# A change to a kernel

A Trainium2 kernel in Tile. Each change is traced through the code before it is run; then its result is given, and at the end why.

## The inputs

From the reference program:

~~~python
D_MODEL = 1024
BATCH = 1
SEQ = 512
DEPTH = 2
N_EVEN = (DEPTH + 1) // 2
N_ODD = DEPTH // 2
M_WIDTH = D_MODEL // 2
M_HEADS = 4
M_HEAD_DIM = M_WIDTH // M_HEADS
M_CONV = 4
QKV_BLOCK = 4
M_CHUNK = 64
S_WIDTH = D_MODEL // 2
S_GROUP = 16
S_GROUPS = S_WIDTH // S_GROUP
S_STATE = 64
DT_MIN = 1e-3
DT_MAX = 1e-1
IN_EVEN = 2 * M_WIDTH + S_WIDTH
MIX_EVEN = M_WIDTH + S_WIDTH
H_EXPAND = 128
H_HEADS = D_MODEL // H_EXPAND
H_WIDTH = H_HEADS * H_EXPAND
H_CHUNK = 64
IN_ODD = 4 * H_WIDTH
D_FF = -(-8 * D_MODEL // (3 * 256)) * 256
EPS = 1e-6
GRID_W = 64
CHUNK = 128
Q_BLOCK = 128
N_HEADS = 8
N_KV_HEADS = 2
HEAD_DIM = 64
GQA_GROUP = N_HEADS // N_KV_HEADS
ATTN_WIDTH = N_HEADS * HEAD_DIM
KV_WIDTH = N_KV_HEADS * HEAD_DIM
SG_HEADS = 8
SG_HEAD_DIM = 64
SG_WIDTH = SG_HEADS * SG_HEAD_DIM
MIX_WIDTH = ATTN_WIDTH + SG_WIDTH
IN_WIDTH = ATTN_WIDTH + 2 * KV_WIDTH + 2 * SG_WIDTH
D_FF_2 = 2816
CONV_W = 3
ROPE_THETA = 10000.0
_drawn_inputs = setup_inputs
def setup_inputs(seed=0):
    out = dict(first_inputs(seed))
    for name, value in second_inputs(seed + 1).items():
        if name != "x":
            out[name + "_2"] = value
    return out
def setup_inputs(seed=0):
    import zlib
    import numpy as np
    out = dict(_drawn_inputs(seed))
    spreads = {}
    factors = {'ab_conv_b': 3.871,
     'ab_a_re': 8.0,
     'ab_b_glu': 8.0,
     'c_lb_raw': 7.497,
     'q_norm_g_2': 7.096,
     'k_norm_g_2': 7.112,
     'sg_norm_g_2': 6.507,
     'sg_b_2': 3.343,
     'conv_b_2': 5.971}
    for name, (base, spread) in spreads.items():
        noise = np.random.default_rng([zlib.crc32(name.encode()), seed]).standard_normal(out[name].shape)
        drawn = base * np.exp(spread * noise) if base else spread * noise
        out[name] = __import__('jax').numpy.asarray(drawn.astype(out[name].dtype))
    for name, factor in factors.items():
        out[name] = (out[name] * factor).astype(out[name].dtype)
    return out
~~~

## The kernel

This version passes the check below. Parts that the changes do not touch are left out, as marked.

~~~python
from contextlib import ExitStack, nullcontext
import numpy as np
import concourse.bass as bass
import concourse.tile as tile
from concourse import mybir
from concourse._compat import with_exitstack
F32 = mybir.dt.float32
F32R = mybir.dt.float32r
AF = mybir.ActivationFunctionType
ALU = mybir.AluOpType
AX = mybir.AxisListType
PSUM = bass.MemoryType.PSUM
L = 512
D = 1024
KD = 8
# ... lines 16 to 19 left out
def _constants():
# ... lines 21 to 28 left out
    inv = 1.0 / (10000.0 ** (np.arange(0, 32, 2, dtype=np.float32) / np.float32(32.0)))
# ... lines 30 to 34 left out
    for nm, a in (("cos", cos), ("sin", sin)):
        parts[nm] = a.reshape(NT, 128, 64).transpose(1, 0, 2).reshape(128, NT * 64).astype(np.float32)
    off, cols = {}, 0
    for nm, a in parts.items():
# ... lines 39 to 96 left out
        for nm, a in v:
# ... lines 98 to 101 left out
def tile_blocks(ctx: ExitStack, tc: tile.TileContext, A: dict, P: dict, off: dict, cst: bass.AP, out: bass.AP, phases=None, taps=None):
    nc = tc.nc
    V, S, G, T, Q = nc.vector, nc.scalar, nc.gpsimd, nc.tensor, nc.sync
# ... lines 105 to 111 left out
    def act(out, in_, func=AF.Copy, scale=1.0, bias=None, accum=None):
        kw = {}
        if bias is not None:
            kw["bias"] = bias
        if accum is not None:
            kw["accum_out"] = accum
        S.activation(out=out, in_=in_, func=func, scale=scale, **kw)
    def tt(out, a, b, op=ALU.mult, eng=None):
        return (eng or V).tensor_tensor(out=out, in0=a, in1=b, op=op)
    def stt(out, a, s, b, op0=ALU.mult, op1=ALU.add):
        return V.scalar_tensor_tensor(out=out, in0=a, scalar=s, in1=b, op0=op0, op1=op1)
    def ts(out, a, s1, op0=ALU.mult, s2=None, op1=None, eng=None):
        kw = {"op1": op1} if op1 is not None else {}
        (eng or V).tensor_scalar(out=out, in0=a, scalar1=s1, scalar2=s2, op0=op0, **kw)
    const = ctx.enter_context(tc.tile_pool(name="const", bufs=1))
    resid = ctx.enter_context(tc.tile_pool(name="resid", bufs=1))
    raw_p = ctx.enter_context(tc.tile_pool(name="raw", bufs=3))
    w_p = ctx.enter_context(tc.tile_pool(name="w", bufs=3))
    ev = ctx.enter_context(tc.tile_pool(name="ev", bufs=2))
    sm = ctx.enter_context(tc.tile_pool(name="sm", bufs=2))
    mm_p = ctx.enter_context(tc.tile_pool(name="mm", bufs=4, space=PSUM))
    aux_p = ctx.enter_context(tc.tile_pool(name="aux", bufs=3, space=PSUM))
# ... lines 134 to 137 left out
    def chain_tile():
        return aux_p.tile([128, 512], F32, tag="chain", name="chain", bufs=1)
    def cpart(nm):
        o, n = _OFF[nm]
# ... lines 142 to 149 left out
        G.tensor_tensor(out=out, in0=in_, in1=mhalf[:, 0:in_.shape[1]], op=ALU.pow)
    vec = const.tile([128, P["vec"].shape[1]], F32, name="vec")
    cols = {}
    for nm, (k, c, n) in off.items():
        if k == "vec":
            cols[nm] = [vec[:, c + i:c + i + 1] for i in range(n)]
    def vpart(nm):
        _, c, n = off[nm]
        return vec[:, c:c + n]
    fetched = {}
    def fetch_w(W, k0, nk, c0, nco):
        n = nk * nco
        raw = raw_p.tile([128, 1024], F32, tag="raw", name="raw")
        Q.dma_start(
            out=raw[:, 0:n].rearrange("p (k m) -> p k m", k=nk),
            in_=W[k0 * 128:(k0 + nk) * 128, c0:c0 + nco].rearrange("(k p) m -> p k m", p=128),
        )
        return raw
    def load_w(W, k0, nk, c0, nco):
        n = nk * nco
        raw = fetched.pop((k0, nk, c0, nco), None) or fetch_w(W, k0, nk, c0, nco)
# ... lines 171 to 173 left out
        tt(wl[:, 0:n], raw[:, 0:n], wh[:, 0:n].bitcast(F32), ALU.subtract)
        return tuple(t[:, 0:n].rearrange("p (k m) -> p k m", k=nk) for t in (wh, wl))
    def split(hi, lo, x, g):
        act(hi, x, scale=g)
        return stt(lo, x, g, hi.bitcast(F32), ALU.mult, ALU.subtract)
    def proj_fm(*a, **kw):
        for _ in proj_steps(*a, **kw):
            pass
    def proj_steps(specs, xh, xl, K, outer_first=True, kfirst=0, first_tile=None):
        groups = []
        i = 0
        while i < len(specs):
            n = 2 if (i == 0 and outer_first) else 1
            groups.append(specs[i:i + n])
            i += n
        for gi, grp in enumerate(groups):
            ps = [[(first_tile if first_tile and gi == 0 else mm_tile)() for _ in range(2)] for _ in grp]
            done = 0
            for k0 in list(range(kfirst, K, 4)) + list(range(0, kfirst, 4)):
                nk = min(4, K - k0)
                ws = [load_w(W, k0, nk, c0, 256) for W, c0, _ in grp]
                if len(grp) > 1:
                    for k in range(nk):
                        for ci, (wh, wl) in enumerate(ws):
# ... lines 198 to 207 left out
            for ci, (_, _, evict) in enumerate(grp):
# ... lines 209 to 211 left out
    def proj_fine(specs, xh, xl, K):
        loads = [(W, k0, min(4, K - k0), c0, 256) for W, c0, _ in specs for k0 in range(0, K, 4)]
        ahead = [load_w(*loads[0])]
        for W, c0, evict in specs:
            ps = [mm_tile() for _ in range(2)]
            for k0 in range(0, K, 4):
                nk = min(4, K - k0)
                loads.pop(0)
                if loads:
                    ahead.append(load_w(*loads[0]))
                wh, wl = ahead.pop(0)
                for m in range(2):
                    for k in range(nk):
                        passes(ps[m], wh, wl, k, m, xh[k0 + k], xl[k0 + k], k0 + k == 0, k0 + k == K - 1)
                        if k0 + k == K - 1:
                            evict(m, ps[m])
                        yield
    def passes(ps, wh, wl, k, m, xh, xl, first, last):
        h, l = wh[:, k, m * 128:(m + 1) * 128], wl[:, k, m * 128:(m + 1) * 128]
        T.matmul(ps, h, xh, start=first, stop=False)
        T.matmul(ps, h, xl, start=False, stop=False)
        T.matmul(ps, l, xh, start=False, stop=last)
    FULL = slice(0, 512)
    HALF = (slice(0, 256), slice(256, 512))
    def halves(loads, fetch, products, after=None, begin=None):
# ... lines 237 to 239 left out
        def run(h):
            order = loads if h == 0 else loads[-3:] + loads[:-3]
            for n, key in enumerate(order):
                ws = get(key)
                if n + 1 < len(order):
                    kept[order[n + 1]] = get(order[n + 1])
                elif h == 1 and after:
                    after()
                if h == 0 and n >= len(order) - 3:
                    held[key] = ws
                yield from products(h, key, ws, order)
# ... lines 251 to 254 left out
    def fm_halves(specs, xh, xl, K, tiles, late=None, **kw):
        loads = [(0, k0) for k0 in range(0, K, 4)] if len(specs) == 1 else TWO
        def products(h, key, ws, order):
            i, k0 = key
            nk = min(4, K - k0)
            mine = [k for c, k in order if c == i]
            for m in range(2):
# ... lines 262 to 265 left out
                if k0 == mine[-1]:
                    if late is None:
                        specs[i][2](m, o, HALF[h], key == order[-1])
                    else:
                        late.append((specs[i][2], m, o, HALF[h]))
# ... lines 271 to 273 left out
    ENGINES = {T.engine}
    def weave(gen, plan):
        for i, _ in enumerate(gen):
            for f in plan.get(i, ()):
                f()
    def proj_last(specs, n, xh, xl, K, b):
        proj_fm(specs[:-n], xh, xl, K, outer_first=False)
        tiles = [[mm_tile() for _ in range(2)] for _ in range(n)][::-1]
        with tc.manual_schedule(engines=ENGINES):
# ... lines 283 to 294 left out
    def proj_first(specs, b):
        tiles = [[mm_tile() for _ in range(2)] for _ in range(2)]
        if b.swap:
            tiles.reverse()
        late = []
        with tc.manual_schedule(engines=ENGINES):
            first, second = fm_halves(specs[:2], b.xh, b.xl, KD, tiles, late, begin=b.begin)
            weave(first, first_plan(b))
            plan = second_plan(b)
            plan[5] = [lambda: flush(late, 4)]
            weave(second, plan)
            flush(late, 4)
        proj_fm(specs[2:], b.xh, b.xl, KD, outer_first=False, first_tile=aux_tile)
    def flush(late, n):
        for f, *a in late[:n]:
            f(*a)
        del late[:n]
    def proj_tm(W, c0, nco, xh, xl, K, evict, b=None):
        if b:
            late = []
            with tc.manual_schedule(engines=ENGINES):
                first, second = tm_halves(W, c0, nco, xh, xl, K, evict, late, begin=b.begin)
                weave(first, first_plan(b))
                plan = second_plan(b)
                plan[3].append(lambda: flush(late, 2))
                weave(second, plan)
                flush(late, 2)
        else:
            ps = [mm_tile() for _ in range(NT)]
            for _ in tm_steps(W, c0, nco, xh, xl, K, ps, range(NT), evict):
                pass
    def tm_halves(W, c0, nco, xh, xl, K, evict, late=None, **kw):
        ps = [mm_tile() for _ in range(NT)]
        step = 1024 // nco
        def products(h, k0, ws, order):
            for tb in (2 * h, 2 * h + 1):
                o = ps[tb][:, 0:nco]
                for k in range(step):
                    tm_passes(o, *ws, k, xh[k0 + k], xl[k0 + k], tb, k0 == order[0] and k == 0, k0 == order[-1] and k == step - 1)
                if k0 == order[-1]:
                    if late is None:
                        evict(tb, o)
                    else:
                        late.append((evict, tb, o))
                yield
        return halves(list(range(0, K, step)), lambda k0: load_w(W, k0, step, c0, nco), products, **kw)
    def tm_fine(W, c0, nco, xh, xl, K, evict):
        ps = [mm_tile() for _ in range(NT)]
        step = 1024 // nco
        ahead = load_w(W, 0, step, c0, nco)
        for k0 in range(0, K, step):
            ws = ahead
            if k0 + step < K:
                ahead = load_w(W, k0 + step, step, c0, nco)
# ... lines 349 to 355 left out
    def fm_pair(specs, xh, xl, halves_k):
        ps = [[mm_tile() for _ in range(2)] for _ in specs]
        loads = [(i, k0) for k0 in halves_k for i in range(2)]
        ahead = [load_w(specs[i][0], k0, 4, specs[i][1], 256) for i, k0 in loads[:2]]
        for n in range(0, len(loads), 2):
            ws, ahead = ahead, []
            for k in range(4):
# ... lines 363 to 368 left out
                if k == 1 and n + 2 < len(loads):
                    ahead.append(load_w(specs[loads[n + 2][0]][0], loads[n + 2][1], 4, specs[loads[n + 2][0]][1], 256))
                if k == 3 and n + 2 < len(loads):
                    ahead.append(load_w(specs[loads[n + 3][0]][0], loads[n + 3][1], 4, specs[loads[n + 3][0]][1], 256))
                yield
    def tm_passes(o, wh, wl, k, xh, xl, tb, first, last):
        sl = slice(tb * 128, (tb + 1) * 128)
        T.matmul(o, xh[:, sl], wh[:, k, :], start=first, stop=False)
        T.matmul(o, xl[:, sl], wh[:, k, :], start=False, stop=False)
        T.matmul(o, xh[:, sl], wl[:, k, :], start=False, stop=last)
    def tm_steps(W, c0, nco, xh, xl, K, ps, tbs, evict):
        step = 1024 // nco
        for k0 in range(0, K, step):
            nk = min(step, K - k0)
            wh, wl = load_w(W, k0, nk, c0, nco)
# ... lines 384 to 393 left out
    def acc_sq(acc, j, src, sl=FULL, last=False):
        if j == 0:
            act(acc[:, sl], src, AF.Square)
        else:
            n = sl.stop - sl.start
            sq = ev.tile([128, 512], F32, tag="sq", name="sq")
            act(sq[:, 0:n], src, AF.Square)
            tt(acc[:, sl], acc[:, sl], sq[:, 0:n], ALU.add, eng=V if last else G)
    def col_stats(acc, n, r=None, tbs=range(NT)):
        ps = aux_tile()
        c = slice(tbs[0], tbs[-1] + 1)
        for tb in tbs:
            T.matmul(ps[:, tb:tb + 1], acc[:, tb * 128:(tb + 1) * 128], ones, start=True, stop=True)
        ms = sm.tile([128, NT], F32, tag="ms", name="ms")
        ts(ms[:, c], ps[:, c], 1.0 / n, ALU.mult, EPS, ALU.add)
        if r is None:
            r = sm.tile([128, NT], F32, tag="rcol", name="rcol")
        pow_mhalf(r[:, c], ms[:, c])
        return r
    def bcast_psum(r, tbs=range(NT)):
        ps = aux_tile()
        for tb in tbs:
            T.matmul(ps[:, tb * 128:(tb + 1) * 128], r[:, tb:tb + 1].to_broadcast([128, 128]), ident, start=True, stop=True)
        return ps
    def bcast_rows(r):
        ps = bcast_psum(r)
        rb = ev.tile([128, 512], F32, tag="rb", name="rb", bufs=1)
        V.tensor_copy(out=rb, in_=ps)
        return rb
    xT = [resid.tile([128, 512], F32, name=f"x{j}") for j in range(KD)]
    def xs_tiles():
        return (
            [resid.tile([128, 512], F32R, tag=f"xh{j}", name=f"xh{j}") for j in range(KD)],
            [resid.tile([128, 512], F32R, tag=f"xl{j}", name=f"xl{j}") for j in range(KD)],
        )
    def acc_tile():
        return ev.tile([128, 512], F32, tag="acc", name="acc", bufs=1)
    def pre_norm(g, update=None):
        xh, xl = xs_tiles()
        acc = acc_tile()
        for j in range(KD):
            src = (update(j) if update else None) or xT[j]
            split(xh[j], xl[j], src, g[j])
            acc_sq(acc, j, src)
        return xh, xl, col_stats(acc, D)
    class Bound:
        def __init__(self, mix, g, gn, rows, first=None):
            self.mix, self.g, self.gn, self.first = mix, g, gn, first
            self.acc = ev.tile([128, 512], F32, tag="accm", name="accm", bufs=1)
            self.accx = acc_tile()
            self.rm = sm.tile([128, NT], F32, tag="rm", name="rm")
            self.r = sm.tile([128, NT], F32, tag="rcol", name="rcol")
            self.rb = ev.tile([128, 512], F32, tag="rb", name="rb", bufs=1) if rows else None
# ... lines 447 to 451 left out
        def evict(self, j):
            def f(m, ps, sl=FULL, late=False):
                with tc.high_priority(400) if late else nullcontext():
                    acc_sq(self.acc, j + m, ps, sl, last=late)
                    act(self.mix[j + m][:, sl], ps, scale=self.g[j + m])
            return f
        def post(self, h):
            with tc.high_priority(400):
                col_stats(self.acc, D, self.rm, (2 * h, 2 * h + 1))
        def rows(self, h):
            ps = bcast_psum(self.rm, (2 * h, 2 * h + 1))
            self.rbm = ev.tile([128, 256], F32, tag="rbm", name="rbm")
            with tc.high_priority(400):
                self.prev = V.tensor_copy(out=self.rbm, in_=ps[:, HALF[h]])
        def update(self, h, lo, hi):
# ... lines 467 to 469 left out
            for j in range(lo, hi):
                with tc.issue_after(self.prev.ins):
                    if j < KD:
                        mix, x = self.mix[j][:, sl], xT[j][:, sl]
# ... lines 474 to 479 left out
                        act(self.xh[j][:, sl], x, scale=self.gn[j])
                    if j >= 2:
                        j -= 2
                        self.prev = stt(self.xl[j][:, sl], xT[j][:, sl], self.gn[j], self.xh[j][:, sl].bitcast(F32), ALU.mult, ALU.subtract)
        def squares(self, h, lo, hi):
            for j in range(lo, hi):
                acc_sq(self.accx, j, xT[j][:, HALF[h]], HALF[h])
        def pre(self, h):
            col_stats(self.accx, D, self.r, (2 * h, 2 * h + 1))
        def pre_rows(self, h):
            if self.rb is not None:
                ps = bcast_psum(self.r, (2 * h, 2 * h + 1))
                V.tensor_copy(out=self.rb[:, HALF[h]], in_=ps[:, HALF[h]])
    def ffn_first(layer, bound, gn, rows, nxt):
        with tc.tile_pool(name=f"ffa{layer}", bufs=1) as gp, tc.tile_pool(name=f"fft{layer}", bufs=2) as tp:
            rb = bound.rb
# ... lines 496 to 498 left out
            def ev1(c):
                def f(m, ps, sl=FULL):
                    t = silu.get(c + m)
                    if t is None:
                        t = silu[c + m] = tp.tile([128, 512], F32, tag="t1", name="t1")
                    tt(t[:, sl], ps, rb[:, sl])
                    act(t[:, sl], t[:, sl], AF.Silu)
                return f
            def ev3(c):
                def f(m, ps, sl=FULL):
                    i = c + m
                    t = tp.tile([128, 512], F32, tag="t3", name="t3")[:, sl]
                    tt(t, ps, rb[:, sl])
                    tt(t, t, silu[i][:, sl])
                    act(gh[i][:, sl], t)
                    tt(gl[i][:, sl], t, gh[i][:, sl].bitcast(F32), ALU.subtract)
# ... lines 515 to 521 left out
            mix += [gp.tile([128, 512], F32, name=f"mix{j}") for j in range(4, KD)]
            bound = Bound(mix, cols["norm_g"][(layer * 4 + 3) * 8:(layer * 4 + 4) * 8], gn, rows, nxt)
            proj_last([(W2, j * 128, bound.evict(j)) for j in range(0, KD, 2)], 1, gh, gl, FF, bound)
        return bound
    def ffn_second(layer, last):
        xh, xl, rcol = pre_norm(cols["ffn_norm_g_2"][layer * 8:(layer + 1) * 8])
        with tc.tile_pool(name=f"fb{layer}", bufs=1) as gp, tc.tile_pool(name=f"fbt{layer}", bufs=2) as tp:
            rb = bcast_rows(rcol)
# ... lines 530 to 538 left out
            def conv(ch, ps):
                buf = cbuf[nxt[0] % len(cbuf)]
                nxt[0] += 1
                tt(buf[:, 1:513], ps, rb)
                w = [cw[(layer * 3 + i) * 44 + ch] for i in range(3)]
                y = tp.tile([128, 512], F32, tag="y", name="y")
                act(y, buf[:, 1:513], AF.Identity, scale=w[1], bias=cb[layer * 44 + ch])
                stt(y, buf[:, 0:512], w[0], y)
                stt(y, buf[:, 2:514], w[2], y)
# ... lines 548 to 555 left out
            def evu(c):
                def f(m, ps):
# ... lines 558 to 561 left out
                    tt(gl[i], y, gh[i].bitcast(F32), ALU.subtract)
                return f
            W = A["w_up_2"][layer]
            specs = []
            for c in range(0, FF, 2):
                specs += [(W, c * 128, evg(c)), (W, (FF + c) * 128, evu(c))]
            proj_fm(specs, xh, xl, KD)
            Wd = A["w_down_2"][layer]
            def add(j):
                def f(m, ps, sl=FULL, _=None):
                    x = xT[j + m][:, sl]
                    tt(x, x, ps, ALU.add)
                    if last:
                        Q.dma_start(out=out[(j + m) * 128:(j + m + 1) * 128, sl], in_=x)
                return f
            specs = [(Wd, j * 128, add(j)) for j in range(0, KD, 2)]
            if not last:
                proj_fm(specs, gh, gl, FF, outer_first=False)
            else:
                proj_fm(specs[:-1], gh, gl, FF, outer_first=False)
                with tc.manual_schedule(engines=ENGINES):
                    for half in fm_halves(specs[-1:], gh, gl, FF, [[mm_tile() for _ in range(2)]]):
                        weave(half, {})
    def mixer_ab(scr_u):
        W = A["ab_w_in"][0]
        with tc.tile_pool(name="ab", bufs=1) as mp, tc.tile_pool(name="abt", bufs=2) as tp:
            def slot(i, shape, nm, dt=F32):
                return mp.tile(shape, dt, tag=f"s{i}", name=nm)
            def tmp(tag="ta", dt=F32):
                return tp.tile([128, 512], dt, tag=tag, name=tag)
            s5a = mp.tile([128, P["s5a"].shape[1]], F32, name="s5a")
            s5b = slot(7, [128, 2048], "s5b")
            def spart(nm):
                k, c, n = off[nm]
                return (s5a if k == "s5a" else s5b)[:, c:c + n]
            def fetch(c, k0):
                fetched[k0, 4, 1024 + c * 128, 256] = fetch_w(W, k0, 4, 1024 + c * 128, 256)
            ng = 64
            Q.dma_start(out=vec[:, 0:ng], in_=P["vec"][:, 0:ng])
            fetch(0, 0)
            for j in range(4):
                Q.dma_start(out=xT[j], in_=A["x"][j])
            Q.dma_start(out=s5a, in_=P["s5a"])
            fetch(0, 4)
            for j in range(4, KD):
                Q.dma_start(out=xT[j], in_=A["x"][j])
            fetch(2, 0)
            Q.dma_start(out=vec[:, ng:], in_=P["vec"][:, ng:])
            xh, xl = xs_tiles()
            accx = acc_tile()
# ... lines 612 to 621 stand in the diff
            bre, bim, cre, cim = (spart(n).rearrange("p (j q) -> p j q", q=16) for n in ("bre", "bim", "cre", "cim"))
            def block_diag(out, nm, eng=None):
                wr = vpart(nm).rearrange("p (m e) -> p m e", m=4)
                for m in range(4):
                    tt(out[:, m].rearrange("p (n e) -> p n e", e=4), blk4.rearrange("p (n e) -> p n e", e=4),
                       wr[:, m:m + 1, :].to_broadcast([128, 32, 4]), eng=eng)
            sel = mp.tile([128, 8], F32, name="sel")
            tt(sel, ident[:, 0:8], ident[:, 32:40], ALU.add, eng=G)
            tt(sel, sel, ident[:, 64:72], ALU.add, eng=G)
            tt(sel, sel, ident[:, 96:104], ALU.add, eng=G)
            wif = vpart("ab_w_if").rearrange("p (k g) -> p k g", k=12)
            bif = vpart("ab_b_if")
            ts(wif[:, 4:8], wif[:, 4:8], float(np.float32(128 ** -0.5)), eng=G)
            wg = ev.tile([128, 2, 4, 32], F32, tag="rbm", name="wg")
            G.memset(wg, 0.0)
            psg = chain_tile()
            for i, nm in enumerate(("ab_wq", "ab_wk", "ab_wv")):
                bdT = tmp("tb").rearrange("p (m e) -> p m e", m=4)
                block_diag(bdT, nm + "T", G)
                for m in range(4):
                    T.matmul(psg[:, (i * 4 + m) * 8:(i * 4 + m + 1) * 8], bdT[:, m], wif[:, i * 4 + m, :], start=True, stop=True)
            pg = psg[:, 0:96].rearrange("p (i m g) -> p i m g", i=3, m=4)
            wgk = mp.tile([128, 4, 8], F32, name="wgk")
# ... lines 645 to 711 stand in the diff
                    tt(t.rearrange("p (s c) -> p c s", s=8), ps.rearrange("p (c s) -> p c s", s=8), rb.rearrange("p (c s) -> p c s", s=8))
                    Q.dma_start(out=scr_u[c + mi], in_=t)
                return f
            xm = slot(3, [128, 4, 516], "xm")
            V.memset(xm[:, :, 0:3], 0.0)
            def ev_xm(c):
                def f(mi, ps):
                    tt(xm[:, c + mi, 3:515], ps, rb)
                return f
            def ev_zm(c):
                def f(mi, ps):
# ... lines 723 to 729 stand in the diff
                if q_first:
                    sh = [128, 8, 16, n]
                    av, bv = a.rearrange("p j (q t) -> p j q t", t=1), b.rearrange("p j (q t) -> p j q t", q=1)
                else:
                    sh = [128, 8, n, 16]
                    av, bv = a.rearrange("p j (t q) -> p j t q", t=1), b.rearrange("p j (t q) -> p j t q", q=1)
                tt(o, av.to_broadcast(sh), bv.to_broadcast(sh), eng=eng)
            def end_state_tables():
                bbr, bbi, b1, b2 = (s5b[:, 1024 + i * 256:1280 + i * 256].rearrange("p (j q) -> p j q", q=16) for i in range(4))
                g16r, g16i = (b_(c.rearrange("p (j a) -> p j a", a=1), 16) for c in (gr, gi))
                cmul(V, bbr, bbi, bre, bim, g16r, g16i, b1, b2)
                for hj, eng in enumerate((V, G)):
                    js = slice(hj * 8, hj * 8 + 8)
                    pr, pi = par[:, js, 1:9], pai[:, js, 1:9]
                    t = slot(8 + hj, [128, 8, 16, 8], "tz")
                    outer(eng, zr[:, js], bbr[:, js], pr, 8, True)
                    outer(eng, t, bbi[:, js], pi, 8, True)
                    tt(zr[:, js], zr[:, js], t, ALU.subtract, eng=eng)
                    outer(eng, zi[:, js], bbr[:, js], pi, 8, True)
                    outer(eng, t, bbi[:, js], pr, 8, True)
                    tt(zi[:, js], zi[:, js], t, ALU.add, eng=eng)
            def start_state_tables():
                tc_ = slot(8, [128, 8, 9, 16], "tc")
                for hj in range(2):
                    js = slice(hj * 8, hj * 8 + 8)
                    outer(V, cr[:, js], cre[:, js], pcr[:, js], 9, False)
                    outer(V, tc_, cim[:, js], pci[:, js], 9, False)
                    tt(cr[:, js], cr[:, js], tc_, ALU.subtract)
                    outer(V, ci[:, js], cre[:, js], pci[:, js], 9, False)
                    outer(V, tc_, cim[:, js], pcr[:, js], 9, False)
                    stt(ci[:, js], ci[:, js], -1.0, tc_, ALU.mult, ALU.subtract)
            def end_transpose(b4):
                for i, z in enumerate((zr, zi)):
                    ps = aux_tile()
                    for jj in range(4):
                        T.transpose(ps[:, jj * 128:(jj + 1) * 128], z[:, b4 * 4 + jj].rearrange("p q s -> p (q s)"), ident)
                    t = tmp("ta" if i == 0 else "tb")
                    act(t, ps)
                    zT[b4, i] = t
            def end_states(b4):
                ps = aux_tile()
                pv = ps.rearrange("p (i j c) -> p i j c", i=2, j=4)
                for i in range(2):
                    t = zT.pop((b4, i))
                    for jj in range(4):
                        for g2 in range(2):
                            T.matmul(pv[g2 * 64:(g2 + 1) * 64, i, jj, :],
                                     t[:, jj * 128 + g2 * 64:jj * 128 + (g2 + 1) * 64],
                                     U[:, (b4 * 4 + jj) * 2 + g2, :], start=True, stop=True)
                act(X[:, :, b4 * 4:b4 * 4 + 4, :], pv)
            def scan():
                Xv = X.rearrange("p i j (b r) -> p i j b r", r=8)
                a8s = mp.tile([128, 2, 16], F32, name="a8s")
                ts(a8s[:, 0], pwi[:, :, 1], -1.0, eng=G)
                G.tensor_copy(out=a8s[:, 1], in_=pwi[:, :, 1])
                sh = [128, 2, 16, 8]
                A8r = pwr[:, :, 1:2].rearrange("p (i j) b -> p i j b", i=1).to_broadcast(sh)
                A8i = a8s.rearrange("p i (j b) -> p i j b", b=1).to_broadcast(sh)
                sct = ev.tile([128, 512], F32, tag="sq", name="sct")
# ... lines 789 to 794 left out
                cy = ev.tile([128, 2, 16, 8], F32, tag="rbm", name="cy")
                G.memset(cy[:, :, :, 0], 0.0)
                w1, w2 = t[:, :, :, 0], u[:, :, :, 0]
                p8s = mp.tile([128, 2, 16], F32, name="p8s")
                ts(p8s[:, 0], pwi[:, :, 8], -1.0, eng=G)
                G.tensor_copy(out=p8s[:, 1], in_=pwi[:, :, 8])
                p8r = pwr[:, :, 8:9].rearrange("p j i -> p i j").to_broadcast([128, 2, 16])
# ... lines 802 to 806 left out
                for hj in range(2):
                    js = slice(hj * 8, hj * 8 + 8)
                    for i in range(2):
# ... lines 810 to 812 left out
                        cyr, cyi = (cy[:, c, js].rearrange("p j (b a) -> p j b a", a=1).to_broadcast([128, 8, 8, 8]) for c in range(2))
                        pr, pi = (w[:, js, 0:8].rearrange("p j (a r) -> p j a r", a=1).to_broadcast([128, 8, 8, 8])
                                  for w in ((pwr, pwi) if i == 0 else (pwi, pwr)))
                        tt(o, cyr, pr)
                        tt(t, cyi, pi, eng=G)
                        tt(o, o, t, ALU.subtract if i == 0 else ALU.add)
                        tt(o[:, :, :, 1:8], o[:, :, :, 1:8], Xv[:, i, js, :, 0:7], ALU.add)
            def conv(m):
                cw, cb = cols["ab_conv_w"], cols["ab_conv_b"]
                t = tmp()
                act(t, xm[:, m, 3:515], AF.Identity, scale=cw[12 + m], bias=cb[m])
                for kk in range(3):
                    stt(t, xm[:, m, kk:kk + 512], cw[kk * 4 + m], t)
                act(xc[:, m], t, AF.Silu)
            def responses(b4):
                hs = hsl[b4 // 2]
                pp = aux_tile()
                for jj in range(4):
                    j = b4 * 4 + jj
                    for z, c_, first in ((zr, cr, True), (zi, ci, False)):
                        for g2 in range(2):
                            sl = slice(g2 * 64, (g2 + 1) * 64)
                            T.matmul(pp[g2 * 64:g2 * 64 + 16, jj * 128:(jj + 1) * 128], z[sl, j, :, 7],
                                     c_[sl, j, 0:8].rearrange("p a b -> p (a b)"), start=first, stop=not first)
                for g2 in range(2):
                    sl = slice(g2 * 64, g2 * 64 + 16)
                    act(hs[sl, (b4 % 2) * 4:(b4 % 2) * 4 + 4].rearrange("p g a b -> p (g a b)"), pp[sl, :])
            def toeplitz(hj):
                hs = hsl[hj]
                dT = spart("dT")
                dd = tmp("tb")[:, 0:128].rearrange("p (g q) -> p g q", q=16)
                for g2 in range(2):
                    sl = slice(g2 * 64, g2 * 64 + 16)
                    tt(dd[sl], ident[sl, g2 * 64:g2 * 64 + 16].rearrange("p (a q) -> p a q", a=1).to_broadcast([16, 8, 16]),
                       dT[sl, hj * 8:hj * 8 + 8].rearrange("p (g a) -> p g a", a=1).to_broadcast([16, 8, 16]))
# ... lines 848 to 851 left out
            def queries_keys(m):
# ... lines 853 to 857 left out
                act(kk_[m], ps, scale=float(np.float32(128 ** -0.5)))
# ... lines 859 to 863 left out
            def head_decay(h):
                mb = chain_tile()
                T.matmul(mb, ident[0:4, h:h + 1].to_broadcast([4, 128]), mr, start=True, stop=True)
                if h % 2:
                    wt = slot(3, [128, 1280], "wt")
                    Ws = [wt[:, o:o + 512 - sb * 128] for sb, o in enumerate((0, 512, 896, 1152))]
                else:
                    Ws = [resid.tile([128, 512 - sb * 128], F32, tag=f"xl{4 + sb}", name=f"wt{sb}") for sb in range(NT)]
                for sb in range(NT):
# ... lines 873 to 875 left out
                    ts(w[:, 0:128], mb[:, s0:s0 + 128], cc[:, sb, h:h + 1], ALU.add, 0.0, ALU.min)
                    act(w[:, 0:128], w[:, 0:128], AF.Exp)
                    if n > 128:
                        act(w[:, 128:n], mb[:, s0 + 128:512], AF.Exp, bias=cc[:, sb, h:h + 1])
# ... lines 880 to 890 left out
            def head_b(h):
# ... lines 892 to 894 left out
                for tb in range(NT):
# ... lines 896 to 898 left out
                    nums.append(o)
# ... lines 900 to 908 left out
                V.reciprocal(out=rd, in_=rd)
                tt(t, rd, rd)
                tt(t, t, mv[:, :, 1])
                ts(t, t, EPS, ALU.add)
                pow_mhalf(t, t)
                tt(sc_, t, rd)
                stt(sh, mv[:, :, 0], -1.0, sc_, ALU.mult, ALU.mult)
                hn = tmp("tb")
                for tb in range(NT):
                    ts(hn[:, tb * 128:(tb + 1) * 128], nums[tb][:, 0:128], sc_[:, tb:tb + 1], ALU.mult, sh[:, tb:tb + 1], ALU.add)
                live[h] = hn
            def head_c(h):
# ... lines 921 to 925 left out
                act(o, xc[:, h], scale=cols["ab_skip"][h])
                stt(o, pp, cols["ab_mh_gain"][h], o)
                tt(o, o, sz[:, h])
                act(mh[h], o)
                tt(ml[h], o, mh[h].bitcast(F32), ALU.subtract)
            def ssm_out(b4):
                pp = aux_tile()
                for jj in range(4):
# ... lines 934 to 937 left out
                    for i, c_ in enumerate((cr, ci)):
                        for g2 in range(2):
                            sl = slice(g2 * 64, (g2 + 1) * 64)
                            T.matmul(o[sl], Xp[i, j // 8][sl, j % 8, :], c_[sl, j, 1:9].rearrange("p a b -> p (a b)"), start=False, stop=i == 1)
                act(ys[:, :, b4 * 4:b4 * 4 + 4].rearrange("p s j q -> p j s q"), pp.rearrange("p (j s q) -> p j s q", j=4, s=8))
            def ssm_fm(hj):
# ... lines 944 to 949 left out
                for m in (hj * 2, hj * 2 + 1):
                    act(yh[:, m], yf[:, m])
                    tt(yl[:, m], yf[:, m], yh[:, m].bitcast(F32), ALU.subtract)
            def ev_glu(c):
                def f(mi, ps):
# ... lines 955 to 961 left out
                    tt(ml[4 + m].rearrange("p (c s) -> p s c", s=8), zv, hv.bitcast(F32), ALU.subtract)
                return f
            zT, live, Xp = {}, {}, {}
            with tc.manual_schedule(engines={T.engine}):
                for _ in proj_fine([(W, c * 128, ev_xm(c)) for c in (0, 2)], xh, xl, KD):
# ... lines 967 to 971 left out
                pc = ev.tile([128, 3, 16, 9], F32, tag="sq", name="pc")
                pcr, pci, pwr = (pc[:, i] for i in range(3))
                for t in range(9):
                    act(pcr[:, :, t], par[:, :, 8 - t])
                    act(pci[:, :, t], pai[:, :, 8 - t])
                with tc.issue_after(last_split.ins):
                    end_state_tables()
                    start_state_tables()
                pwi = mp.tile([128, 16, 9], F32, name="pwi")
                G.memset(pwr[:, :, 0], 1.0)
                G.memset(pwi[:, :, 0], 0.0)
                G.tensor_copy(out=pwr[:, :, 1], in_=par[:, :, 0])
                G.tensor_copy(out=pwi[:, :, 1], in_=pai[:, :, 0])
                powers(G, pwr, pwi, lambda lo, hi: slice(lo, hi))
                sz = slot(7, [128, 4, 512], "sz")
                zm = proj_fine([(W, 512 + c * 128, ev_zm(c)) for c in (0, 2)], xh, xl, KD)
                def fill(gen, n):
                    for _ in range(n):
                        next(gen, None)
# ... lines 991 to 1005 left out
                for hj in range(2):
                    hsl[hj] = mp.tile([128, 8, 8, 16], F32, tag="hs", name=f"hs{hj}")
# ... lines 1008 to 1011 left out
                    if hj == 0:
                        ps = chain_tile()
                        for i, src in enumerate((xc[:, :, :], xm[:, :, 3:515])):
# ... lines 1015 to 1019 left out
                for i, nm in enumerate(("ab_wq", "ab_wk", "ab_wv")):
                    block_diag(bd[:, i], nm)
# ... lines 1022 to 1025 left out
                ga = mp.tile([128, NT, 8], F32, name="ga")
                tt(ga, ps[:, 0:32].rearrange("p (t g) -> p t g", t=NT), bif.rearrange("p (a g) -> p a g", a=1).to_broadcast([128, NT, 8]), ALU.add)
                gf = ga[:, :, 4:8]
                lf, le, lw, lg = (mp.tile([128, NT, 4], F32, name=nm) for nm in ("lf", "le", "lw", "lg"))
                act(le, gf, AF.Abs)
                act(le, le, AF.Exp, scale=-1.0)
                ts(lw, le, 1.0, ALU.add)
                act(lg, lw, AF.Ln)
                ts(lw, lw, -1.0, ALU.add)
                tt(le, le, lw, ALU.subtract)
                tt(lg, lg, le, ALU.add)
                ts(lf, gf, 0.0, ALU.min)
                tt(lf, lf, lg, ALU.subtract)
                fr, mr = (ev.tile([4, 512], F32, tag=t, name=nm, bufs=1) for t, nm in (("accm", "fr"), ("acc", "mr")))
# ... lines 1040 to 1049 left out
                V.tensor_tensor_scan(out=fr, data0=ones[0:4].to_broadcast([4, 512]), data1=ps[0:4, :], initial=0.0, op0=ALU.mult, op1=ALU.add)
                tt(cr4, cr4, fr, ALU.subtract)
# ... lines 1052 to 1054 left out
                ts(mr, mr, -1.0)
# ... lines 1056 to 1066 left out
                cc = mp.tile([128, NT, 4], F32, name="cc")
                em = mp.tile([128, NT, 4], F32, name="em")
                V.tensor_copy(out=cc.rearrange("p a b -> p (a b)"), in_=ps[:, 0:16])
                act(em.rearrange("p a b -> p (a b)"), ps[:, 16:32], AF.Exp, scale=-1.0)
# ... lines 1071 to 1100 left out
                m23, mh4, ml4 = (slot(i, [128, 4, 512], nm, F32R) for i, nm in ((1, "m23"), (3, "mh4"), (2, "ml4")))
# ... lines 1102 to 1104 left out
                glu = proj_fine([(A["ab_w_glu"][0], c * 128, ev_glu(c)) for c in (0, 2)],
# ... lines 1106 to 1110 left out
            mix = [mixa[j // 4][:, j % 4] for j in range(KD)]
            bound = Bound(mix, cols["norm_g"][8:16], cols["norm_g"][16:24], True, (A["ffn_w3"][0], 0, 4, 0, 256))
            proj_last([(A["ab_w_out"][0], j * 128, bound.evict(j)) for j in range(0, KD, 2)], 2, mh, ml, KD, bound)
        return bound
    def hgrn(bound):
        W = A["c_w_in"][0]
        with tc.tile_pool(name="hg", bufs=1) as hp, tc.tile_pool(name="hgt", bufs=2) as tp:
            rb, rcol = bound.rb, bound.r
# ... lines 1119 to 1128 left out
            tt(e0, e0, m, ALU.subtract)
            tt(e1, e1, m, ALU.subtract)
            act(lbc[:, 0:2], lbc[:, 0:2], AF.Exp)
            tt(sm2, e0, e1, ALU.add)
            V.reciprocal(out=sm2, in_=sm2)
# ... lines 1134 to 1136 left out
            tt(lb, lb, p0, ALU.subtract)
            ts(oml, lb, -1.0, ALU.mult, 1.0, ALU.add)
# ... lines 1139 to 1143 left out
            def ev_f(c):
                def f(mi, ps, sl=FULL):
                    j = c + mi
                    k, b = kk[j][:, sl], bb[j][:, sl]
                    tt(k, ps, rb[:, sl])
                    act(k, k, AF.Sigmoid)
                    ts(b, k, oml[:, j:j + 1], ALU.mult, lb[:, j:j + 1], ALU.add)
                    ts(k, b, -1.0, ALU.mult, 1.0, ALU.add)
                return f
            def ev_q(c):
                def f(mi, ps):
                    j = c + mi
                    tt(qq[j], ps, rb)
# ... lines 1157 to 1160 left out
            def decay(j):
                act(bb[j], bb[j], AF.Ln)
                V.tensor_tensor_scan(out=bb[j], data0=rst, data1=bb[j], initial=0.0, op0=ALU.mult, op1=ALU.add)
            def ev_i(half):
                def f(tb, ps):
                    act(vt[tb][:, half * 512:(half + 1) * 512], ps, scale=rcol[:, tb:tb + 1])
                return f
            def ev_g(half):
                def f(tb, ps):
                    act(gt[tb][:, half * 512:(half + 1) * 512], ps, AF.Silu, scale=rcol[:, tb:tb + 1])
# ... lines 1171 to 1176 left out
            def prepare(j):
# ... lines 1178 to 1181 left out
                act(dec, bl.rearrange("p c s -> p (c s)"), AF.Exp)
                dd = tp.tile([128, 512], F32, tag="ta", name="ta")
                tt(c8(dd), bl.to_broadcast([128, 8, 64]), c8(b), ALU.subtract)
                qi = tp.tile([128, 512], F32, tag="qi", name="qi")
                act(qi, b, AF.Exp)
                qa = tp.tile([128, 512], F32, tag="qa", name="qa")
                act(qa, dd, AF.Exp, scale=-1.0)
                act(dd, dd, AF.Exp)
# ... lines 1190 to 1194 left out
            def scores(j):
# ... lines 1196 to 1204 left out
                with tc.high_priority(400):
                    tt(k2[:, :, 0, :], k2[:, :, 0, :], d2[:, :, 1, :].to_broadcast([128, NT, 64]))
                pT = tp.tile([128, NT, 128], F32, tag="pT", name="pT")
                tt(pT, sc.rearrange("p (u t) -> p u t", u=NT),
                   causal.rearrange("p (a t) -> p a t", a=1).to_broadcast([128, NT, 128]))
                tt(q2[:, :, 1, :], q2[:, :, 1, :], d2[:, :, 0, :].to_broadcast([128, NT, 64]))
# ... lines 1211 to 1239 left out
            def values(j):
# ... lines 1241 to 1249 left out
                sq = ev.tile([128, 512], F32, tag="sq", name="sq")
# ... lines 1251 to 1277 left out
            with tc.manual_schedule(engines=ENGINES):
                now = 0.0
                for gen, d in ((tm_fine(W, 2560, 512, xh, xl, KD, ev_i(1)), 1.28), (fq(0), 0.64), (fq(2), 0.64), (fq(4), 0.64), (fq(6), 0.64),
                               (tm_fine(W, 3072, 512, xh, xl, KD, ev_g(0)), 1.28), (tm_fine(W, 3584, 512, xh, xl, KD, ev_g(1)), 1.28)):
                    for _ in gen:
                        now += d
                        while events and events[0][0] <= now:
                            _, _, f, j = events.pop(0)
# ... lines 1286 to 1307 left out
    def attention(layer, bound=None):
        if bound is None:
            xh, xl, rcol = pre_norm(cols["attn_norm_g_2"][layer * 8:(layer + 1) * 8])
        else:
            xh, xl, rcol = bound.xh, bound.xl, bound.r
        W = A["w_in_2"][layer]
        with tc.tile_pool(name=f"at{layer}", bufs=1) as ap, tc.tile_pool(name=f"att{layer}", bufs=2) as tp:
# ... lines 1315 to 1344 left out
            def head_rms(src, n, dst, nm):
                sq = tp.tile([128, 512], F32, tag="p", name="hsq", bufs=6)
# ... lines 1347 to 1443 left out
            def values(n):
# ... lines 1445 to 1453 left out
                if p == 3:
                    act(oT[:, :, qb * 128:(qb + 1) * 128], po.rearrange("p (a b) -> p a b", a=4))
                    sq = ev.tile([128, 4, 128], F32, tag="sq", name="sq")
# ... lines 1457 to 1466 left out
            def act_square(tb):
                sq = ev.tile([128, 512], F32, tag="sq", name="sq")
# ... lines 1469 to 1499 left out
            order = [(p + g2 * 4, qb) for qb in range(NT) for p in range(4) for g2 in range(2)]
# ... lines 1501 to 1613 left out
def build(nc, x):
    arrays, A, P = {}, {}, {}
    for name, a in _big(x).items():
        a = np.ascontiguousarray(a)
        arrays[f"in_{name}"] = a
        A[name] = nc.dram_tensor(f"in_{name}", a.shape, mybir.dt.from_np(a.dtype), kind="ExternalInput").ap()
# ... lines 1620 to 1635 left out
~~~

## The check

Each version is built for the chip and then run in the instruction-level simulator with its race detector on. The run must end, and the outputs must be finite and agree with the reference within bounds. A version can fail by a data race, a semaphore race, a deadlock, NaN or inf, wrong values, a read of memory that it has not written, or a refusal by the build. The simulator fills memory that was never written with NaN and refuses most reads of bytes that still belong to an earlier tile. Tile gives a tile its slot at its first write; tiles of one tag take their slots in the order in which the code first writes them, while other ready work may be reordered; a deadlock over slots is found when the kernel is built.

## Change 1, to the kernel above

~~~diff
--- before.py
+++ after.py
@@ -612,10 +612,17 @@
             with tc.high_priority(400):
                 for j in range(KD):
                     split(xh[j], xl[j], xT[j], cols["norm_g"][j])
-                    acc_sq(accx, j, xT[j], last=True)
-                ps = bcast_psum(col_stats(accx, D))
-                rb = ev.tile([128, 512], F32, tag="rb", name="rb", bufs=1)
-                last_split = V.tensor_copy(out=rb, in_=ps)
+                    if j % 2:
+                        sq = ev.tile([128, 512], F32, tag="sq", name="sq")
+                        tt(sq, xT[j], xT[j], eng=G)
+                        last_split = tt(accx, accx, sq, ALU.add)
+                    else:
+                        acc_sq(accx, j, xT[j], last=True)
+            rb = ev.tile([128, 512], F32, tag="rb", name="rb", bufs=1)
+            def stats_rows():
+                nonlocal last_split
+                with tc.high_priority(400):
+                    last_split = V.tensor_copy(out=rb, in_=bcast_psum(rcol))
             Q.dma_start(out=s5b[:, 0:1024], in_=P["s5b"])
             blk4 = mp.tile([128, 128], F32, name="blk4")
             Q.dma_start(out=blk4, in_=cpart("blk4"))
@@ -645,67 +652,68 @@
             V.tensor_copy(out=wgk, in_=pg[:, 1])
             tt(wg[:, 0, :, 0:8], pg[:, 0], wgk, ALU.add)
             V.tensor_copy(out=wg[:, 1, :, 0:8], in_=pg[:, 2])
-            sm16 = mp.tile([128, 12, 16], F32, name="sm16")
-            nsm = [0]
-            def col16():
-                nsm[0] += 1
-                return sm16[:, nsm[0] - 1]
-            def cmul(eng, o_r, o_i, xr, xi, yr, yi, t, u):
-                tt(t, xr, yr, eng=eng)
-                tt(u, xi, yi, eng=eng)
-                tt(o_r, t, u, ALU.subtract, eng=eng)
-                tt(t, xr, yi, eng=eng)
-                tt(u, xi, yr, eng=eng)
-                tt(o_i, t, u, ALU.add, eng=eng)
-            are, aim, ldt = spart("are"), spart("aim"), spart("ldt")
-            dt = col16()
-            act(dt, ldt, AF.Exp)
-            mag, th, k, r, s1, s2, cs = (col16() for _ in range(7))
-            tt(mag, are, dt)
-            act(mag, mag, AF.Exp)
-            tt(th, aim, dt)
-            magic = 12582912.0
-            ts(k, th, float(np.float32(1 / (2 * np.pi))), ALU.mult)
-            ts(k, k, magic, ALU.add)
-            ts(k, k, magic, ALU.subtract)
-            stt(r, k, -6.28125, th)
-            stt(r, k, -1.93500518798828125e-3, r)
-            stt(r, k, -3.0199159819567e-7, r)
-            ts(r, r, 3.1415925, ALU.min, -3.1415925, ALU.max)
-            act(s1, r, AF.Sin)
-            act(s2, r, AF.Sin, scale=0.5)
-            tt(cs, s2, s2)
-            ts(cs, cs, -2.0, ALU.mult, 1.0, ALU.add)
-            par, pai = (mp.tile([128, 16, 9], F32, name=nm) for nm in ("par", "pai"))
-            V.memset(par[:, :, 8], 1.0)
-            V.memset(pai[:, :, 8], 0.0)
-            ar, ai = par[:, :, 7], pai[:, :, 7]
-            tt(ar, mag, cs)
-            tt(ai, mag, s1)
-            def b_(c, n):
-                return c.to_broadcast([128, 16, n])
-            pt1, pt2 = (mp.tile([128, 16, 4], F32, name=nm) for nm in ("pt1", "pt2"))
-            def powers(eng, pr, pi, order):
-                for t in (1, 2, 4):
-                    cmul(eng, pr[:, :, order(t + 1, 2 * t + 1)], pi[:, :, order(t + 1, 2 * t + 1)],
-                         pr[:, :, order(1, t + 1)], pi[:, :, order(1, t + 1)],
-                         b_(pr[:, :, order(t, t + 1)], t), b_(pi[:, :, order(t, t + 1)], t), pt1[:, :, 0:t], pt2[:, :, 0:t])
-            powers(V, par, pai, lambda lo, hi: slice(9 - hi, 9 - lo))
-            am1, inv, gr, gi = (col16() for _ in range(4))
-            t1, t2 = k, r
-            ts(am1, ar, -1.0, ALU.add)
-            tt(inv, are, are)
-            tt(t1, aim, aim)
-            tt(inv, inv, t1, ALU.add)
-            V.reciprocal(out=inv, in_=inv)
-            tt(t1, am1, are)
-            tt(t2, ai, aim)
-            tt(gr, t1, t2, ALU.add)
-            tt(gr, gr, inv)
-            tt(t1, ai, are)
-            tt(t2, am1, aim)
-            tt(gi, t1, t2, ALU.subtract)
-            tt(gi, gi, inv)
+            with tc.issue_after(last_split.ins):
+                sm16 = mp.tile([128, 12, 16], F32, name="sm16")
+                nsm = [0]
+                def col16():
+                    nsm[0] += 1
+                    return sm16[:, nsm[0] - 1]
+                def cmul(eng, o_r, o_i, xr, xi, yr, yi, t, u):
+                    tt(t, xr, yr, eng=eng)
+                    tt(u, xi, yi, eng=eng)
+                    tt(o_r, t, u, ALU.subtract, eng=eng)
+                    tt(t, xr, yi, eng=eng)
+                    tt(u, xi, yr, eng=eng)
+                    tt(o_i, t, u, ALU.add, eng=eng)
+                are, aim, ldt = spart("are"), spart("aim"), spart("ldt")
+                dt = col16()
+                act(dt, ldt, AF.Exp)
+                mag, th, k, r, s1, s2, cs = (col16() for _ in range(7))
+                tt(mag, are, dt)
+                act(mag, mag, AF.Exp)
+                tt(th, aim, dt)
+                magic = 12582912.0
+                ts(k, th, float(np.float32(1 / (2 * np.pi))), ALU.mult)
+                ts(k, k, magic, ALU.add)
+                ts(k, k, magic, ALU.subtract)
+                stt(r, k, -6.28125, th)
+                stt(r, k, -1.93500518798828125e-3, r)
+                stt(r, k, -3.0199159819567e-7, r)
+                ts(r, r, 3.1415925, ALU.min, -3.1415925, ALU.max)
+                act(s1, r, AF.Sin)
+                act(s2, r, AF.Sin, scale=0.5)
+                tt(cs, s2, s2)
+                ts(cs, cs, -2.0, ALU.mult, 1.0, ALU.add)
+                par, pai = (mp.tile([128, 16, 9], F32, name=nm) for nm in ("par", "pai"))
+                V.memset(par[:, :, 8], 1.0)
+                V.memset(pai[:, :, 8], 0.0)
+                ar, ai = par[:, :, 7], pai[:, :, 7]
+                tt(ar, mag, cs)
+                tt(ai, mag, s1)
+                def b_(c, n):
+                    return c.to_broadcast([128, 16, n])
+                pt1, pt2 = (mp.tile([128, 16, 4], F32, name=nm) for nm in ("pt1", "pt2"))
+                def powers(eng, pr, pi, order):
+                    for t in (1, 2, 4):
+                        cmul(eng, pr[:, :, order(t + 1, 2 * t + 1)], pi[:, :, order(t + 1, 2 * t + 1)],
+                             pr[:, :, order(1, t + 1)], pi[:, :, order(1, t + 1)],
+                             b_(pr[:, :, order(t, t + 1)], t), b_(pi[:, :, order(t, t + 1)], t), pt1[:, :, 0:t], pt2[:, :, 0:t])
+                powers(V, par, pai, lambda lo, hi: slice(9 - hi, 9 - lo))
+                am1, inv, gr, gi = (col16() for _ in range(4))
+                t1, t2 = k, r
+                ts(am1, ar, -1.0, ALU.add)
+                tt(inv, are, are)
+                tt(t1, aim, aim)
+                tt(inv, inv, t1, ALU.add)
+                V.reciprocal(out=inv, in_=inv)
+                tt(t1, am1, are)
+                tt(t2, ai, aim)
+                tt(gr, t1, t2, ALU.add)
+                tt(gr, gr, inv)
+                tt(t1, ai, are)
+                tt(t2, am1, aim)
+                tt(gi, t1, t2, ALU.subtract)
+                tt(gi, gi, inv)
             def ev_us(c):
                 def f(mi, ps):
                     t = tmp()
@@ -723,7 +731,13 @@
                     tt(sz[:, c + mi], ps, rb)
                     act(sz[:, c + mi], sz[:, c + mi], AF.Silu)
                 return f
-            proj_fm([(W, 1024 + c * 128, ev_us(c)) for c in (0, 2)], xh, xl, KD, outer_first=False)
+            with tc.manual_schedule(engines=ENGINES):
+                gen = proj_fine([(W, 1024 + c * 128, ev_us(c)) for c in (0, 2)], xh, xl, KD)
+                for i, _ in enumerate(gen):
+                    if i == 15:
+                        rcol = col_stats(accx, D)
+                    if i == 19:
+                        stats_rows()
             U = slot(10, [128, 32, 64], "U")
             Q.dma_start(out=U, in_=scr_u.rearrange("m (g q) (s c) -> (q s) (m g) c", q=16, s=8))
             def outer(eng, o, a, b, n, q_first):
~~~

### Trace

1. The hunks, in diff order.
 - Hunk 1, statistics: odd `j` squares `xT[j]` on GpSimd into `sq` (pool `ev`, tag "sq", 2 slots) and adds on VectorE. `col_stats` and `bcast_psum` leave this place. `rb` (tag "rb", `bufs=1`) keeps its `ev.tile` call but loses its write here. That write moves into `stats_rows()`.
 - Hunk 2, the S5 coefficient block: the same instructions, now indented under `with tc.issue_after(last_split.ins)`. Tiles `sm16`, `par`, `pai`, `pt1`, `pt2` keep their shapes.
 - Hunk 3, the `us` projection: `proj_fm(..., outer_first=False)` becomes `proj_fine` under `tc.manual_schedule(engines=ENGINES)`. `col_stats(accx, D)` is called at `i == 15` and `stats_rows()` at `i == 19`. PSUM pools `mm` (4) and `aux` are used.

2. Hunk 1, the accumulator by hand. At j=0, `acc_sq` takes `act(acc[:, sl], src, AF.Square)`, so `accx` is first written there. At j=1, `tt(sq, xT[j], xT[j], eng=G)` writes the whole 128x512 of `sq`, then `tt(accx, accx, sq, ALU.add)` adds it. At j=2, `acc_sq` allocates another "sq" slot, squares on ScalarE and adds on VectorE, because `last=True` selects `V`. At j=7 the last addition is the new form, giving a total of eight squares. Slots of "sq" alternate between two. Each is freed by the VectorE add that reads it, and Tile tracks that release. The GpSimd operands are all SBUF float32, so the rule that GpSimd cannot access PSUM is not touched. `G.tensor_tensor` with both inputs the same tile is ordinary elementwise work. The sum is complete.

3. Hunk 1, names. Is `last_split` bound before use? `tt` returns the instruction of `tensor_tensor`, j=7 binds it, and `last_split.ins` is read in hunk 2 after the loop. `nonlocal last_split` finds a binding in `mixer_ab`, since the loop assigns it there. `rcol` in `stats_rows` is a closure variable of `mixer_ab`, assigned at `i == 15`, before the call at `i == 19`. Python raises nothing here.

4. Hunk 2. `issue_after` adds an edge from each traced instruction to `last_split.ins` only on that instruction's own engine, here VectorE. `last_split` is the j=7 addition, which depends on `xT[7]`, a DMA, and earlier work. Could that edge close a cycle? The addition reads `accx`, `sq` and `xT[7]`; none of them is produced by the coefficient block. The block comes later in the program than its target, so the edge points backwards and no cycle forms. The functions `cmul`, `powers` and `b_` stay in the same Python scope, because a `with` makes none; later uses such as `cmul(V, ...)` and `powers(G, ...)` still resolve.

5. Later, `with tc.issue_after(last_split.ins)` around `end_state_tables()` uses the value rebound by `stats_rows()`, which is the copy into `rb`. That copy is traced at `i == 19` of the new loop, before those calls. It is again a backwards edge.

6. Hunk 3, weights. `proj_fine` builds `loads` as (c0=1024, k0=0), (1024, 4), (1280, 0), (1280, 4). The three prefetched keys are `fetch(0, 0)`, `fetch(0, 4)`, `fetch(2, 0)`, giving `(0,4,1024,256)`, `(4,4,1024,256)`, `(0,4,1280,256)`. Loads pop them in that order; the fourth calls `fetch_w`. Raw has three slots, and the fourth write waits for the first raw's reader, which depends only on arrived data. At most two split weights are held in `ahead` plus the one in use, inside a pool of three. PSUM: two `mm_tile()` per spec, four in all, equal to `bufs=4`. The weight path is sound.

7. Hunk 3, counting the yields. For spec 0, with `K = 8`:
 - k0=0, m=0, k=0..3 are yields i=0..3.
 - k0=0, m=1 are i=4..7.
 - k0=4, m=0, k=0..3 are i=8..11. At k=3, `k0 + k == K - 1` is 7 == 7, so `evict(0, ps[0])` runs before the yield numbered 11.
 - k0=4, m=1 are i=12..15. `evict(1, ps[1])` runs before yield 15 is handed to the loop body.
 Spec 1 covers i=16..31, with evictions before yields 27 and 31.

8. What do those evictions read? `ev_us` has `t = tmp()` and then `tt(t.rearrange(...), ps.rearrange("p (c s) -> p c s", s=8), rb.rearrange("p (c s) -> p c s", s=8))`. So the evictions before yields 11 and 15 both read all 512 columns of `rb`.

9. Who has written `rb` by then? The only write is `V.tensor_copy(out=rb, in_=bcast_psum(rcol))` inside `stats_rows()`, called in the body at `i == 19`. At yield 11 neither `rcol` nor `rb` exists as data; `col_stats` is called only at `i == 15`, after the second eviction has already been traced.

10. Could something reorder the read behind the write? `proj_fine` calls `evict(m, ps[m])` directly; it holds no `late` list as `fm_halves` does. `manual_schedule` names only `T.engine`, while the eviction is on VectorE. `high_priority(400)` raises scheduling priority but does not turn an earlier-traced read into a consumer of a later write. Dependencies come from the access history in traced order, so the copy at 19 is a write after those reads: it must follow them. The proper order is excluded on every schedule.

11. Does an earlier `rb` tile lend its bytes? "rb" is first allocated in `ev` by this code in the printed path of `mixer_ab`. Even with an older holder, the new tile has no slot until its first write, and the old bytes would belong to another tile. The read at yield 11 therefore has no written source at all. In the version before, the copy was traced ahead of `proj_fm`, which closed exactly this.

12. The remaining places. `col_stats` at 15 writes PSUM columns 0..3 of an `aux` tile with float32 matmuls, each `start=True, stop=True`, on columns that nothing accumulates into. `bcast_psum` at 19 writes four disjoint 128-column groups the same way. These sit between accumulation groups of spec 1 in other `mm` tiles, hence other banks. The TensorE order waits at 19 on `pow_mhalf` in GpSimd and VectorE work that depends on `accx`, not on spec 1. The evictions at 27 and 31 read `rb` after its write and are sound.

13. Weighing. The new squaring, the edges, the weight slots and the PSUM banks hold. The first two `us` evictions read `rb` eight and four yields ahead of its only write, on every schedule. The expected failure is a read of a tile never written. Should it be let through, NaN would reach `scr_u`, but the unwritten read is met first.

Verdict before the run: it reads memory that it has not written, or goes out of bounds (chance of passing: 4 in 100).

### Result

The version read memory that it had not written, or went out of bounds.

~~~text
RuntimeError: Attempt to read data for sbuf tensor rb_177 (id: 47) accessed memory that's uninitialized
~~~

## Trying a fix

Steps 8 and 9 found this fault: `rb_177` (id 47) is the tile `rb`, read by the `ev_us` evictions before yields 11 and 15, while its copy is traced at 19. The write must precede yield 11; moving both triggers nine yields earlier supplies it and keeps their distance.

~~~diff
--- before.py
+++ after.py
@@ -735,7 +735,7 @@
                 gen = proj_fine([(W, 1024 + c * 128, ev_us(c)) for c in (0, 2)], xh, xl, KD)
                 for i, _ in enumerate(gen):
-                    if i == 15:
+                    if i == 6:
                         rcol = col_stats(accx, D)
-                    if i == 19:
+                    if i == 10:
                         stats_rows()
             U = slot(10, [128, 32, 64], "U")
~~~

The body at 10 runs before the generator resumes to make the eviction preceding yield 11, so all four evictions become readers of the copy. TensorE now waits sooner for `accx`, which depends on `xT` and the squares, not on any eviction. The two statistics tiles fit the three `aux` slots and share no bank with the open groups. The remaining risk is a second fault in left-out lines that the first one hid. Chance of passing: 88 in 100.

The patched version passed the check.

The run confirms the new order: at 10 the copy into `rb` is traced before the eviction preceding yield 11. The patched version was not run on a chip. The patch cures the fault. It gives up part of the deferral: 21 projection matmuls, not 48, stand ahead of the statistics matmuls in TensorE order. Holding the first spec's evictions back until after the copy would also mend it. The fit in the `aux` slots rests on `aux_tile`, which is left out.

## Why change 1 failed

A VectorE read of a tile needs a write of the same bytes traced before it, since dependencies follow traced order; that such a read of unwritten memory is refused comes from the stated check and the message. The message does not name the reader; the eviction before yield 11 is likely.

Before the change, the copy into `rb` stood ahead of `proj_fm`, so every eviction was traced after it.

A chip would be harmed too (not run): nothing orders a valid `rb` before the reads, so the products sent to `scr_u` use whatever the bytes held.

The trace in hindsight. The verdict before the run was right, for the right cause. Steps 7 to 10 decided it. The recounted gaps, eight and four yields, hold, as do the sixteen yields per spec and the eight squares.

Step 6's bound on the split weights holds: just before `ahead.pop(0)` two are in `ahead` and `wh, wl` still name the previous one, three in all.

Step 4 is false in "The addition reads `accx`, `sq` and `xT[7]`": `tt(accx, accx, sq, ALU.add)` reads `accx` and `sq`, and `xT[7]` reaches it only through the GpSimd square. Step 12 is false in "between accumulation groups of spec 1": at 15 none of them has begun, and at 19 the one for `m=0` is open until yield 27. Both conclusions stand, the second because the tiles lie in other banks.

The result settles step 11's doubt: the message speaks of uninitialized memory, not of bytes of an older tile. The patched version keeps hunks 1 and 2 whole, so the GpSimd squares and the `issue_after` edges passed the simulator together with the new order; no run tested them alone. The verdict rests on printed lines.

To carry over. When the write of a tile moves into a callback at a numbered yield of a generator, number the yields at which the generator runs its own evictions, and check that every one that reads the tile is traced after the write.
